# A change to a kernel

A Trainium2 kernel in Tile. Each change is traced through the code before it is run; then its result is given, and at the end why.

## The inputs

From the reference program:

~~~python
D_MODEL = 1024
BATCH = 1
SEQ = 256
DEPTH = 1
ATTN_HEADS = 8
HEAD_DIM = 64
ATTN_W = ATTN_HEADS * HEAD_DIM
MOBA_BLOCK = 256
MOBA_TOPK = 3
Q_CHUNK = 64
POOL_GROUPS = 4
POOL_GROUP_W = 128
POOL_W = POOL_GROUPS * POOL_GROUP_W
POOL_WINDOWS = (2, 4, 8, 16)
NUM_BUCKETS = 32
MAX_DISTANCE = 128
D_FF = 2816
CONV_W = 3
EPS = 1e-6
IN_W = 3 * ATTN_W + POOL_W + 2 * D_MODEL
DEPTH_2 = 2
N_HEADS = D_MODEL // HEAD_DIM
FOX_HEADS = N_HEADS // 2
SWA_HEADS = N_HEADS - FOX_HEADS
SWA_KV_HEADS = max(1, SWA_HEADS // 4)
SWA_WINDOW = 128
Q_BLOCK = 128
DSA_HEADS = N_HEADS
DSA_KV_HEADS = max(1, DSA_HEADS // 4)
IDX_HEADS = 8
IDX_DIM = 64
DSA_TOPK_MAX = 256
N_EXPERTS = 8
TOP_K = 2
D_FF_EXPERT = 1408
ROPE_THETA = 10000.0
NORM_EPS = 1e-6
N_EVEN = (DEPTH_2 + 1) // 2
N_ODD = DEPTH_2 // 2
EVEN_SPLITS = (FOX_HEADS * HEAD_DIM, FOX_HEADS * HEAD_DIM, FOX_HEADS * HEAD_DIM, FOX_HEADS,
               SWA_HEADS * HEAD_DIM, SWA_KV_HEADS * HEAD_DIM, SWA_KV_HEADS * HEAD_DIM)
def setup_inputs(seed=0):
    out = dict(first_inputs(seed))
    for name, value in second_inputs(seed + 1).items():
        if name != "x":
            out[name + "_2"] = value
    return out
def setup_inputs(seed=0):
    import zlib
    import numpy as np
    out = dict(_drawn_inputs(seed))
    spreads = {}
    factors = {'ada_b': 2.79,
     'norm1_g': 8.0,
     'q_norm_g': 8.0,
     'k_norm_g': 8.0,
     'rel_bias': 7.348,
     'pool_scale': 8.0,
     'w_branch_attn': 4.063,
     'norm2_g': 7.323,
     'conv_b': 8.0,
     'e_norm_mix_2': 4.575,
     'e_norm_ffn_2': 2.937,
     'e_sinks_2': 19.398,
     'o_norm_mix_2': 3.042,
     'o_router_b_2': 55.936,
     'o_norm_ffn_2': 8.0}
    for name, (base, spread) in spreads.items():
        noise = np.random.default_rng([zlib.crc32(name.encode()), seed]).standard_normal(out[name].shape)
        drawn = base * np.exp(spread * noise) if base else spread * noise
        out[name] = __import__('jax').numpy.asarray(drawn.astype(out[name].dtype))
    for name, factor in factors.items():
        out[name] = (out[name] * factor).astype(out[name].dtype)
    return out
~~~

## The kernel

This version passes the check below. Parts that the changes do not touch are left out, as marked.

~~~python
from contextlib import ExitStack, nullcontext
import numpy as np
import concourse.bass as bass
import concourse.tile as tile
from concourse import mybir
from concourse._compat import with_exitstack
F32 = mybir.dt.float32
F32R = mybir.dt.float32r
I32 = mybir.dt.int32
AF = mybir.ActivationFunctionType
OP = mybir.AluOpType
AX = mybir.AxisListType
T = 256
# ... lines 14 to 18 left out
    at = 0
# ... lines 20 to 29 left out
    at = 0
# ... lines 31 to 45 left out
MOE_UP = _moe_up_chunks()
MOE_DN = [(k0, min(2, 11 - k0)) for k0 in range(0, 11, 2)]
class Stream:
# ... lines 49 to 54 left out
        self.raw, self.parts = {}, {}
# ... lines 56 to 59 left out
            t = self.k.wp.tile([128, 2048], F32, name="raw", bufs=self.n_raw)
# ... lines 61 to 72 left out
    def split_hi(self, n=1):
        if self.open is None:
            if self.n_s == min(len(self.ws), self.n_w + self.n_split):
                return
            i = self.ws[self.n_s]
            self.open = [self.take(i), self.plan[i][-1], 0, 0]
            self.parts[i] = self.k.split_tiles(self.n_split)
        raw, f, at, done = self.open
        if at == done:
            self.open[2] = f if n == 1 else min(f, at + f // n)
            self.k.split_hi(raw, *self.parts[self.ws[self.n_s]], slice(at, self.open[2]))
    def split_lo(self):
        if self.open is None:
            return
        raw, f, at, done = self.open
        self.k.split_lo(raw, *self.parts[self.ws[self.n_s]], slice(done, at))
        self.open[3] = at
        if at == f:
            self.open = None
            self.n_s += 1
            self.load()
# ... lines 94 to 97 left out
        for _ in range(n):
# ... lines 99 to 103 left out
    def next(self, key, ahead=None, finish=True):
# ... lines 105 to 113 left out
class Kernel:
# ... lines 115 to 118 left out
        self.wp = pool("weights")
# ... lines 120 to 125 left out
    def order(self, name):
        e = mybir.EngineType
        m = {"p": e.PE, "v": e.DVE, "a": e.Activation, "s": e.SP, "g": e.Pool}
        o = ORDER[name]
        return self.tc.manual_schedule(engines={m[c] for c in o}) if o else nullcontext()
    def big(self, dt=F32):
        return self.ap.tile([128, 2, T], dt, name="b", bufs=N_BIG)
    def psum(self):
        return self.pp.tile([128, 2, 256], F32, name="ps", bufs=8)
# ... lines 135 to 142 left out
    def split_tiles(self, bufs):
        return tuple(self.wp.tile([128, 2048], F32R, name=name, bufs=bufs) for name in ("whi", "wlo"))
    def split_hi(self, raw, hi, lo, c):
        self.nc.scalar.activation(hi[:, c], raw[:, c], AF.Copy)
    def split_lo(self, raw, hi, lo, c):
        self.nc.vector.tensor_tensor(lo[:, c], raw[:, c], hi[:, c].bitcast(F32), op=OP.subtract)
    def split(self, src, scale=None):
# ... lines 150 to 164 left out
    def parts(w, kt, n):
# ... lines 166 to 176 left out
    def gemm_t(self, key, h, kt, n=256):
        return self.whole(self.gemm_t_steps(key, h, kt, n))
    def gemm_t_steps(self, key, h, kt, n=256, fine=False):
# ... lines 180 to 211 left out
    def gemm_n_steps(self, key, h, fine=False):
# ... lines 213 to 233 left out
    def narrow_weight(self, name):
        nc = self.nc
        raw = self.big()[:, 0, :64]
        nc.gpsimd.dma_start(raw, self.d[name])
        hi = self.cp.tile([128, 64], F32R, name=name + "_hi")
        lo = self.cp.tile([128, 64], F32R, name=name + "_lo")
        nc.scalar.activation(hi, raw, AF.Copy)
        nc.vector.tensor_tensor(lo, raw, hi.bitcast(F32), op=OP.subtract)
        return hi, lo
# ... lines 243 to 259 left out
    def ada_finish(self):
# ... lines 261 to 264 left out
        layer, g, _, (row,) = self.ada_full
# ... lines 266 to 273 left out
        nc.vector.tensor_tensor(self.mod[layer][:, g * 16:g * 16 + 16].rearrange("p (g j) -> p g j", g=4),
                                pt[:, :, 0:128:32].rearrange("p j g -> p g j"),
                                self.cols[:, o:o + 16].rearrange("p (g j) -> p g j", g=4), op=OP.add)
    def mods(self, layer, i):
        return self.mod[layer][:, i * 8:i * 8 + 8]
    def rstd(self, ps, shape, first=None):
        nc = self.nc
        y, a = self.big(), self.big()
        y, a = y[shape], a[shape]
        nc.scalar.activation(y, ps, AF.Ln, bias=self.eps)
        nc.scalar.activation(y, y, AF.Exp, scale=-0.5)
        nc.scalar.activation(a, y, AF.Square)
        if first is not None:
            nc.vector.tensor_tensor(first, first, y, op=OP.mult)
        nc.vector.scalar_tensor_tensor(a, ps, EPS, a, op0=OP.add, op1=OP.mult)
        if first is not None:
            nc.vector.scalar_tensor_tensor(first, a, 3.0, first, op0=OP.subtract, op1=OP.mult)
        nc.vector.scalar_tensor_tensor(y, a, 3.0, y, op0=OP.subtract, op1=OP.mult)
        return y
    def table(self, name):
        self.nc.scalar.preload_act_table_set(name)
    def gain(self, name):
        o = _COLS[name][0] - _COLS["n1"][0]
        return self.gains[:, o:o + 8]
    def norm_begin(self, gain, layer=None, scale_i=None):
        nc = self.nc
        n = self.nrm = {"ms": self.psum(), "sq": {}, "xg": {}}
        n["gs"] = self.gain(gain)
        if layer is not None:
            n["gs"] = self.sp.tile([128, 8], F32, name="gs", bufs=2)
            nc.vector.scalar_tensor_tensor(n["gs"], self.mods(layer, scale_i), 1.0, self.gain(gain),
                                           op0=OP.add, op1=OP.mult)
    def norm_feed(self, i):
        nc, n = self.nc, self.nrm
        n["sq"][i], n["xg"][i] = self.big(), self.big()
        nc.scalar.activation(n["sq"][i], self.x[i], AF.Square)
        for j in range(2):
            k = 2 * i + j
            nc.vector.tensor_scalar(n["xg"][i][:, j], self.x[i][:, j], n["gs"][:, k:k + 1], None, op0=OP.mult)
    def norm_sum_first(self, k):
        n = self.nrm
        if k % 2 == 0:
            n["sq"][k // 2] = self.big()
        self.nc.scalar.activation(n["sq"][k // 2][:, k % 2], self.x[k // 2][:, k % 2], AF.Square)
        self.norm_sum(k)
    def norm_first(self):
        nc, n = self.nc, self.nrm
        r = self.rstd(n["ms"][:, 0], (slice(None), 0))
        xr = []
        for i in range(4):
            xr.append(self.big())
            nc.vector.tensor_tensor(xr[i], self.x[i], r[:, None, :].to_broadcast([128, 2, T]), op=OP.mult)
        self.S.split(1)
        self.S.ada(2)
        self.ada_finish()
        gs = self.sp.tile([128, 8], F32, name="gs", bufs=2)
        nc.vector.scalar_tensor_tensor(gs, self.mods(0, 1), 1.0, self.gain("n1"), op0=OP.add, op1=OP.mult)
        shift = self.mods(0, 0)
        hh, hl = [], []
        for i in range(4):
            th, tl = self.big(F32R), self.big(F32R)
            hh.append(th)
            hl.append(tl)
            for j in range(2):
                k = 2 * i + j
                nc.scalar.activation(th[:, j], xr[i][:, j], AF.Identity, scale=gs[:, k:k + 1], bias=shift[:, k:k + 1])
                nc.vector.tensor_scalar(xr[i][:, j], xr[i][:, j], gs[:, k:k + 1], shift[:, k:k + 1], op0=OP.mult,
                                        op1=OP.add)
                nc.vector.tensor_tensor(tl[:, j], xr[i][:, j], th[:, j].bitcast(F32), op=OP.subtract)
        return hh, hl
    def norm_sum(self, k, first=0):
        n = self.nrm
        self.nc.tensor.matmul(n["ms"][:, 0], self.ones_d, n["sq"][k // 2][:, k % 2], start=k == 2 * first,
                              stop=k == 7)
    def norm_end(self, layer, shift_i, full=False):
        nc, n = self.nc, self.nrm
        shift = self.mods(layer, shift_i)
        hh, hl, hf = [], [], n["xg"]
        r = self.rstd(n["ms"][:, 0], (slice(None), 0), hf[0][:, 0])
        for i in range(4):
            th, tl, tf = self.big(F32R), self.big(F32R), hf[i]
# ... lines 355 to 361 left out
            else:
                nc.vector.tensor_tensor(tf, tf, r[:, None, :].to_broadcast([128, 2, T]), op=OP.mult)
                for j in range(2):
                    self.shift_split(th[:, j], tl[:, j], tf[:, j], shift[:, 2 * i + j:2 * i + j + 1])
        if full:
            for i in range(4):
                for j in range(2):
# ... lines 369 to 371 left out
                    else:
                        nc.vector.tensor_scalar(hf[i][:, j], hf[i][:, j], shift[:, k:k + 1], None, op0=OP.add)
        return (hh, hl, hf) if full else (hh, hl)
    def shift_split(self, hi, lo, src, shift):
        nc = self.nc
        nc.scalar.activation(hi, src, AF.Identity, bias=shift)
        nc.vector.scalar_tensor_tensor(lo, src, shift, hi.bitcast(F32), op0=OP.add, op1=OP.subtract)
    def residual(self, k, ps, gate):
        x = self.x[k // 2][:, k % 2]
        self.nc.vector.scalar_tensor_tensor(x, ps, gate[:, k:k + 1], x, op0=OP.mult, op1=OP.add)
    def acc_begin(self):
        self.acc = [self.psum() for _ in range(4)]
    def acc_add(self, key, act, first, ahead=None):
        self.whole(self.acc_steps(key, act, first, ahead))
    def acc_steps(self, key, act, first, ahead=None, fine=False):
        hi, lo = self.parts(self.S.next(key, ahead), 2, 1024)
        for m in range(8):
            c = slice(m * 128, m * 128 + 128)
# ... lines 390 to 392 left out
            if fine and m in (1, 5):
                self.S.split_part(2)
            if fine and m in (1, 3, 5):
                yield
    def acc_end(self, key, act, gate, n_ada):
        S = self.S
        hi, lo = self.parts(S.next(key, 2), 2, 1024)
        S.split_hi()
        for i in range(4):
            for m in (2 * i, 2 * i + 1):
                c = slice(m * 128, m * 128 + 128)
# ... lines 404 to 408 left out
            self.norm_feed(i)
            if SUM2 and i == 1:
                sq = self.nrm["sq"]
                self.nc.vector.tensor_tensor(sq[1], sq[0], sq[1], op=OP.add)
# ... lines 413 to 415 left out
        S.split_lo()
        if n_ada:
            S.ada(1, True)
        self.norm_sum(4)
        self.norm_sum(5)
        if n_ada:
            S.ada(1, True)
        self.norm_sum(6)
        self.norm_sum(7)
        if n_ada:
            S.ada(n_ada - 2, True)
# ... lines 427 to 431 left out
    HALVES = ((0, slice(0, 128)), (1, slice(128, 384)))
    def attend(self, q, k, v, add, pair, sink=None, after=None):
        nc = self.nc
        ps = self.scores(self.psum(), q, k)
        if callable(add):
            add = add()
        yield
        p = self.sp.tile([128, 384], F32, name="prob", bufs=N_PROB)
        mn, sm = self.tiny(), self.tiny()
        for t, c in self.HALVES:
            nc.vector.tensor_tensor_reduce(out=p[:, c], in0=ps[:, c], in1=add[t], op0=OP.add, op1=OP.min,
                                           scale=1.0, scalar=3e38, accum_out=mn[:, t:t + 1])
        if sink is not None:
            nc.vector.tensor_scalar(mn, mn, sink, None, op0=OP.min)
        for t, c in self.HALVES:
            nc.scalar.activation(p[:, c], p[:, c], AF.Exp, bias=mn[:, t:t + 1], scale=-1.0,
# ... lines 448 to 453 left out
        if sink is not None:
            nc.vector.tensor_tensor(sm, sm, e, op=OP.add)
# ... lines 456 to 460 left out
        pt = self.psum().rearrange("p a b -> p (a b)")
        for i in range(3):
            nc.tensor.transpose(pt[:, i * 128:i * 128 + 128], p[:, i * 128:i * 128 + 128], self.const("ident"))
        pts = self.sp.tile([128, 384], F32, name="probt", bufs=N_PROBT)
        nc.scalar.activation(pts, pt[:, 0:384], AF.Copy)
        pair.append((v, pts))
        yield
        if after:
            ps = self.psum()
            for t, (c, w) in enumerate(((0, 256), (128, 128))):
                for s, (vs, ps_t) in enumerate(pair):
# ... lines 472 to 474 left out
    def weave(self, heads, pieces):
        running, h, p, done, piece = [], 0, 0, 0, None
        while h < len(heads) or p < len(pieces) or running:
            for g in list(running):
                if next(g, "end") == "end":
                    running.remove(g)
                    done += 1
            if h < len(heads) and p >= heads[h][0]:
                g = heads[h][1]()
                next(g)
                running.append(g)
                h += 1
            if piece is None and p < len(pieces) and done >= pieces[p][0]:
                piece = pieces[p][1]()
            if piece is not None and next(piece, "end") == "end":
                piece = None
                p += 1
    def pair_out(self):
        nc = self.nc
        res, pairs = ([], []), {}
        def pair(j):
            return pairs.setdefault(j, [])
        def after(j):
            def f(ps):
                if j % 2 == 0:
                    res[0].append(self.big(F32R))
                    res[1].append(self.big(F32R))
                th, tl = res[0][-1][:, j % 2], res[1][-1][:, j % 2]
                nc.scalar.activation(th, ps[:, 0], AF.Copy)
                nc.vector.tensor_tensor(tl, ps[:, 0], th.bitcast(F32), op=OP.subtract)
            return f
        return res, pair, after
    def setup(self):
# ... lines 508 to 510 left out
        self.table("silu_and_others")
        self.S.load()
        self.x = [self.ap.tile([128, 2, T], F32, name=f"x{i}") for i in range(4)]
# ... lines 514 to 517 left out
        self.ones_d = self.cp.tile([128, 128], F32, name="ones_d")
        nc.vector.memset(self.ones_d, 1.0 / 1024)
# ... lines 520 to 524 left out
        nc.vector.tensor_copy(self.cb.rearrange("p a b c -> p (a b) c"), sc[:, :, None].to_broadcast([128, 16, 32]))
    def rope_tables(self):
        nc, d = self.nc, self.d
        pos_i = self.big(I32)[:, 0]
        nc.gpsimd.dma_start(pos_i, bass.AP(tensor=d["pos"].tensor, offset=d["pos"].offset, ap=[[0, 128], [1, T]]))
        pos = self.big()
# ... lines 531 to 534 left out
        nc.vector.tensor_scalar(kk, ang, float(np.float32(1 / (2 * np.pi))), magic, op0=OP.mult, op1=OP.add)
# ... lines 536 to 539 left out
        for c in (c1, c2, c3):
            nc.vector.scalar_tensor_tensor(ang, kk, -c, ang, op0=OP.mult, op1=OP.add)
# ... lines 542 to 544 left out
        self.sin = self.cp.tile([128, T], F32, name="sin")
        self.cos = self.cp.tile([128, T], F32, name="cos")
        self.sinq = self.cp.tile([128, T], F32, name="sinq")
        self.cosq = self.cp.tile([128, T], F32, name="cosq")
        nc.scalar.activation(kk, ang, AF.Abs)
        nc.scalar.activation(self.sin, ang, AF.Sin)
        nc.scalar.activation(self.cos, kk, AF.Sin, bias=self.half_pi, scale=-1.0)
        nc.vector.tensor_scalar(self.sinq, self.sin, -0.125, None, op0=OP.mult)
        nc.vector.tensor_scalar(self.cosq, self.cos, -0.125, None, op0=OP.mult)
    def rope(self, ps, q=False, n=2):
        nc = self.nc
        cos, sin = (self.cosq, self.sinq) if q else (self.cos, self.sin)
        a, b = self.big()[:, :n], self.big()[:, :n]
        bc = lambda t: t[:, None, :].to_broadcast([128, n, T])
        nc.vector.tensor_tensor(b, ps[:, :n], bc(sin), op=OP.mult)
        nc.vector.tensor_tensor(a, ps[:, :n], bc(cos), op=OP.mult)
        def turn():
            pr = self.psum()[:, :n]
            nc.tensor.matmul(pr, self.const("rot"), b, start=True, stop=True)
            nc.vector.tensor_tensor(a, a, pr, op=OP.add)
        self.late.append(turn)
        return a
    def t5_table(self):
# ... lines 568 to 571 left out
        oh = self.sp.tile([33, 384], F32, name="prob", bufs=N_PROB)
        nc.gpsimd.dma_start(oh, d["onehot"])
        ps = self.psum().rearrange("p a b -> p (a b)")
        nc.tensor.matmul(ps[:8, :384], rb, oh, start=True, stop=True)
        tab = self.sp.tile([8, 384], F32, name="prob", bufs=N_PROB)
# ... lines 577 to 580 left out
    def t5_begin(self):
        nc, dt = self.nc, self.t5
        self.bias_rev = []
        for g in range(4):
            rev = self.big()
# ... lines 586 to 588 left out
    def t5_end(self):
        nc = self.nc
        self.bias = []
        for rev in self.bias_rev:
            ps = self.psum()
            nc.tensor.matmul(ps, self.const("flip"), rev, start=True, stop=True)
            nc.scalar.activation(rev, ps, AF.Copy)
            self.bias.append(rev)
    def pool_bands(self):
# ... lines 598 to 600 left out
        for g in range(4):
            raws.append(self.big())
            nc.sync.dma_start(raws[-1], d["band"][g])
        for g2 in range(2):
            t = self.big()
# ... lines 606 to 609 left out
    def pool_bands_end(self):
        nc = self.nc
        self.band = []
        for raw in self.band_raw:
            b = self.big(F32R)
            nc.vector.tensor_copy(b, raw)
            self.band.append(b)
    def copy_out(self, ps, scale=1.0):
        t = self.big()
        self.nc.scalar.activation(t, ps, AF.Copy, scale=scale)
        return t
    def layer1(self):
        nc, x, S = self.nc, self.x, self.S
# ... lines 623 to 630 left out
        def qk_norm(i, ps):
            sq = self.big()
            nc.scalar.activation(sq, ps, AF.Square)
            def end():
                ms = self.psum()
                nc.tensor.matmul(ms, self.const("blk"), sq, start=True, stop=True)
                r = self.rstd(ms, (slice(None),))
# ... lines 638 to 649 left out
        def pool_piece(g2):
            ps = self.psum()
# ... lines 652 to 658 left out
            m = self.big()
# ... lines 660 to 663 left out
        def pool_w_piece():
            wh, wl = S.next(("pool_w", 0))
            for g2 in range(2):
                ps = self.psum()
                th, tl = self.big(F32R), self.big(F32R)
                for g in range(2):
                    gg = 2 * g2 + g
                    c = slice(gg * 128, gg * 128 + 128)
                    self.mm3(ps[:, g], wh[:, c], wl[:, c], pl[0][g2][:, g], pl[1][g2][:, g], True, True)
                for g in range(2):
                    sc = self.col("ps", 2 * g2 + g)
                    nc.scalar.activation(th[:, g], ps[:, g], AF.Copy, scale=sc)
                    nc.vector.scalar_tensor_tensor(tl[:, g], ps[:, g], sc, th[:, g].bitcast(F32), op0=OP.mult,
                                                   op1=OP.subtract)
                p2[0].append(th)
                p2[1].append(tl)
                yield
        qk_norm(0, *self.gemm_t2((("w_in", 0),), h))
        self.whole(qk_piece(2))
# ... lines 683 to 688 stand in the diff
            def mk(hd=hd):
                j, s = hd // 2, hd % 2
                b = slice(64 * s, 64 * s + 64)
                bias = self.bias[j]
                return self.attend(qk[j // 2][b, j % 2], qk[2 + j // 2][b, j % 2],
                                   [vn[hd // 4][:, t, (hd % 4) * 64:(hd % 4) * 64 + 64] for t in range(2)],
                                   (bias[:, s, 128:256], bias[:, s, :]), pair(j), after=after(j) if s else None)
            heads.append((0 if hd < 4 else 4, mk))
        pieces = [lambda: qk_piece(1), lambda: qk_piece(3), lambda: v_piece(1), lambda: p_piece(0),
                  lambda: pool_piece(0), lambda: p_piece(1), lambda: pool_piece(1), pool_w_piece]
        pieces += [lambda i=i: g_piece(i) for i in range(8)]
        self.weave(heads, [(0, f) for f in pieces])
        self.table("silu_and_others")
        for i in (4, 5, 6, 7, 0, 1, 2, 3):
            nc.scalar.activation(g_sb[i], g_sb[i], AF.Tanh, scale=0.5)
        self.table("natural_log_exp_and_others")
        t1 = []
        for i in range(2):
            for j, ps in enumerate(self.gemm_t(("wbp", i), p2, 4, 512)):
                t = g_sb[4 + 2 * i + j]
                nc.vector.scalar_tensor_tensor(t, t, 1.0, ps, op0=OP.add, op1=OP.mult)
                t1.append(t)
        m = []
        for i in range(2):
            for j, ps in enumerate(self.gemm_t(("wba", i), att, 4, 512)):
                t = g_sb[2 * i + j]
                nc.vector.scalar_tensor_tensor(t, t, 1.0, ps, op0=OP.add, op1=OP.mult)
                nc.vector.tensor_tensor(t, t, t1[2 * i + j], op=OP.add)
                m.append(self.split(t, 0.5))
        self.norm_begin("n2", 0, 4)
# ... lines 719 to 723 left out
    def ffn(self, h, names, gate, conv, begin):
        nc, S = self.nc, self.S
        self.table("silu_and_others")
        def dwconv(ps, base):
            y = self.big()
            cw = lambda tap, j: self.col("cw", tap * 44 + base + j)
            for j in range(2):
                nc.scalar.activation(y[:, j], ps[:, j], AF.Identity, scale=cw(2, j), bias=self.col("cb", base + j))
                nc.vector.scalar_tensor_tensor(y[:, j, 1:], ps[:, j, :T - 1], cw(1, j), y[:, j, 1:], op0=OP.mult,
                                               op1=OP.add)
                nc.vector.scalar_tensor_tensor(y[:, j, 2:], ps[:, j, :T - 2], cw(0, j), y[:, j, 2:], op0=OP.mult,
                                               op1=OP.add)
            return y
        prev = None
        for i in range(11):
            if i == 0:
                pg, pv = self.gemm_t2(((names[0], 0), (names[1], 0)), h)
                S.split(FFN_FIRST)
# ... lines 742 to 745 left out
            g = dwconv(pg, 2 * i) if conv else self.big()
# ... lines 747 to 756 left out
            if i == 10:
                self.table("natural_log_exp_and_others")
# ... lines 759 to 763 left out
    def even(self):
        nc = self.nc
        h = self.norm_end(1, 0)
        fq, fk, fv, sq = {}, {}, {}, {}
# ... lines 768 to 770 left out
        ps = self.gemm_narrow(*self.fgl_w, h)
        ft = self.sp.tile([8, T], F32, name="narrow")
        nc.vector.tensor_scalar(ft, ps[:8, 0], self.col("fb")[:8], None, op0=OP.add)
        fv[0] = self.copy_out(self.gemm_n(("e_in", 4), h))
        pt = self.psum()
# ... lines 776 to 778 left out
        e, u, l, r = (self.tiny(16) for _ in range(4))
        nc.vector.tensor_copy(f, pt[:, 0, :16])
        nc.scalar.activation(e, f, AF.Abs)
        nc.scalar.activation(e, e, AF.Exp, scale=-1.0)
        nc.vector.tensor_scalar(u, e, 1.0, None, op0=OP.add)
# ... lines 784 to 788 left out
        nc.vector.tensor_tensor(l, l, e, op=OP.add)
# ... lines 790 to 793 left out
        def fq_piece():
            fq[1] = self.copy_out((yield from self.gemm_t_steps(("e_in", 1), h, 8, fine=FINE))[0], -0.125)
            pc = self.psum()
# ... lines 797 to 799 left out
            nc.vector.tensor_tensor(cum[:, 8:16], cum[:, 8:16], pc[:, 0, 16:24], op=OP.add)
# ... lines 801 to 804 left out
        def skv_piece():
            ps, = yield from self.gemm_t_steps(("e_in", 8), h, 8, fine=FINE)
            svt = self.big()
            nc.scalar.activation(svt[:, 0], ps[:, 1], AF.Copy)
            self.sk = self.rope(ps[:, 0:1], n=1)
            pt = self.psum()
# ... lines 811 to 813 left out
            nc.scalar.activation(svt[:, 1], pt[:, 0], AF.Copy)
            self.sv = svt[:, 1]
        def sq_piece(i):
            sq[i] = self.rope((yield from self.gemm_t_steps(("e_in", 6 + i), h, 8, fine=FINE))[0], q=True)
        att, pair, after = self.pair_out()
        def fox_bias(hd):
            def f_():
                pb = self.psum()
                for t in range(2):
                    w = 256 - 128 * t
                    nc.tensor.matmul(pb[:, 0, 256 - w:256],
                                     f[:, t * 8 + hd:t * 8 + hd + 1].to_broadcast([128, 128]), tri[:, 0:w],
                                     start=t == 0, stop=t == 1)
                add = self.sp.tile([128, 384], F32, name="fbias", bufs=2)
                nc.vector.scalar_tensor_tensor(add[:, 0:128], pb[:, 0, 0:128], cum[:, hd:hd + 1], mc[:, 128:256],
                                               op0=OP.subtract, op1=OP.add)
                nc.vector.scalar_tensor_tensor(add[:, 128:384], pb[:, 0, :], cum[:, 8 + hd:9 + hd], mc,
                                               op0=OP.subtract, op1=OP.add)
                return add[:, 0:128], add[:, 128:384]
            return f_
        heads = []
        for hd in range(8):
            def mk(hd=hd):
                j, s = hd // 2, hd % 2
                b = slice(64 * s, 64 * s + 64)
                return self.attend(fq[j // 2][b, j % 2], fk[j // 2][b, j % 2],
                                   [fv[hd // 4][:, t, (hd % 4) * 64:(hd % 4) * 64 + 64] for t in range(2)],
                                   fox_bias(hd), pair(j), after=after(j) if s else None)
            heads.append((1 if hd < 4 else 3, mk))
        for j in range(4):
            for s in range(2):
                def mk(j=j, s=s):
                    b = slice(64 * s, 64 * s + 64)
                    return self.attend(sq[j // 2][b, j % 2], self.sk[b, 0],
                                       [self.sv[:, t * 128 + 64 * s:t * 128 + 64 * s + 64] for t in range(2)],
                                       (mw[:, 128:256], mw), pair(4 + j), after=after(4 + j) if s else None,
# ... lines 850 to 854 left out
        def out_piece(i):
            if i == 0:
                self.norm_begin("en2", 1, 4)
                self.acc_begin()
            yield from self.acc_steps(("e_out", i), (att[0][i], att[1][i]), i == 0, 2 if FINE else None, FINE)
        pieces = [(0, fq_piece), (0, fk_piece), (0, fv_piece), (0, skv_piece), (0, lambda: sq_piece(0)),
                  (0, lambda: sq_piece(1)), (0, flush)]
        pieces += [(4 * (i + 1), lambda i=i: out_piece(i)) for i in range(3)]
        self.weave(heads, pieces)
        self.acc_end(("e_out", 3), (att[0][3], att[1][3]), self.mods(1, 2), N_FILL)
        return self.norm_end(1, 3)
    def odd(self):
# ... lines 867 to 873 left out
        ps = self.gemm_narrow(*self.iw_w, h)
        it = self.sp.tile([8, T], F32, name="narrow")
        nc.vector.tensor_scalar(it, ps[:8, 0], float(np.float32(8 ** -0.5 * 64 ** -0.5)), None, op0=OP.mult)
        kvq = {"v": self.copy_out(self.gemm_n(("o_in", 3), h))}
        pt = self.psum()
# ... lines 879 to 885 left out
        def index_head(hd):
            b = slice(64 * (hd % 2), 64 * (hd % 2) + 64)
            j = hd // 2
            ps = self.scores(self.psum(), iq[j // 2][b, j % 2], ik[b, 0])
            yield
            r = self.sp.tile([128, 384], F32, name="prob", bufs=N_PROB)
            nc.scalar.activation(r, ps[:, 0:384], AF.Relu)
            for t, c in self.HALVES:
# ... lines 894 to 896 left out
                else:
                    nc.vector.scalar_tensor_tensor(score[:, c], r[:, c], w, score[:, c], op0=OP.mult, op1=OP.add)
        def select(t):
# ... lines 900 to 910 left out
            nc.vector.tensor_tensor(sel[:, c], sel[:, c], m, op=OP.add)
# ... lines 912 to 918 left out
        att, pair, after = self.pair_out()
        heads = []
        for j in range(8):
            for s in range(2):
                def mk(j=j, s=s):
                    a = j // 4
                    b = slice(64 * s, 64 * s + 64)
                    kv = 2 * a + s
                    return self.attend(kvq[j // 2][b, j % 2], kvq["k"][b, a],
                                       [kvq["v"][:, t, kv * 64:kv * 64 + 64] for t in range(2)],
                                       (sel[:, 0:128], sel[:, 128:384]), pair(j), after=after(j) if s else None)
# ... lines 930 to 933 left out
        def out_piece(i):
            if i == 0:
                self.norm_begin("on2", 2, 4)
                self.acc_begin()
            yield from self.acc_steps(("o_out", i), (att[0][i], att[1][i]), i == 0, 2 if FINE else None, FINE)
        pieces = [(0, lambda: q_piece(2)), (0, lambda: q_piece(3)), (0, flush)]
        pieces += [(4 * (i + 1), lambda i=i: out_piece(i)) for i in range(3)]
        self.weave(heads, pieces)
        self.acc_end(("o_out", 3), (att[0][3], att[1][3]), self.mods(2, 2), 0)
        return self.norm_end(2, 3, full=True)
    def route(self, h):
# ... lines 945 to 949 left out
        ps = self.gemm_narrow(*self.rw_w, (hh, hl))
        lt = self.sp.tile([8, T], F32, name="narrow")
        nc.vector.tensor_scalar(lt, ps[:8, 0], self.col("rb")[:8], None, op0=OP.add)
        turned = []
        for t in range(2):
            for half in range(2):
                ps = self.psum().rearrange("p a (b c) -> p (a b) c", c=128)
# ... lines 957 to 961 left out
            if t == 0:
                pt = self.psum()
# ... lines 964 to 970 left out
        top, r1, r2, tmp = (self.tiny(16) for _ in range(4))
        g, e = self.tiny(4), self.tiny(2)
        cs = [slice(8 * t, 8 * t + 8) for t in range(2)]
# ... lines 974 to 982 left out
        pc = self.psum()
# ... lines 984 to 993 left out
        res, pieces = self.gather(0, 0)
        pieces.pop(0)()
# ... lines 996 to 1002 left out
        nc.vector.tensor_scalar(g[:, 0:2], e, 1.0, None, op0=OP.add)
        nc.vector.reciprocal(g[:, 0:2], g[:, 0:2])
        nc.vector.tensor_tensor(g[:, 2:4], g[:, 0:2], e, op=OP.mult)
        gb = lambda i: g[:, i:i + 2, None].to_broadcast([128, 2, 8])
# ... lines 1007 to 1009 left out
        nc.vector.tensor_tensor(comb, comb, tmp, op=OP.add)
        self.table("silu_and_others")
# ... lines 1012 to 1015 left out
        nc.vector.tensor_tensor(cnt, tot[:, 0:8], tot[:, 8:16], op=OP.add)
        mx = self.sp.tile([1, 1], F32, name="mx")
        nc.vector.tensor_reduce(out=mx, in_=cnt, axis=AX.X, op=OP.max)
        self.most = self.sp.tile([1, 1], I32, name="most")
        nc.vector.tensor_copy(self.most, mx)
        return res, pieces
    def gather(self, pair, over):
        nc = self.nc
        pos = self.pos[over]
        res = {"xg": [], "back": []}
        pm = self.big(F32R)
        ohs = self.big(F32R)
        def begin():
            for e in range(2):
                for t in range(2):
                    i = t * 8 + 2 * pair + e
                    nc.vector.tensor_scalar(pm[:, t, e * 128:e * 128 + 128], self.const("iota"), pos[:, i:i + 1],
                                            None, op0=OP.is_equal)
        def rows(k):
            ps = self.psum()
            for part in range(2):
                for t in range(2):
                    src = self.hn[part][2 * t + k // 4].rearrange("p a b -> p (a b)")
                    nc.tensor.matmul(ps[:, part], src[:, (k % 4) * 128:(k % 4) * 128 + 128], pm[:, t, :],
                                     start=t == 0, stop=t == 1)
            g = self.big(F32R)
            if k % 2 == 0:
                nc.scalar.activation(g, ps, AF.Copy)
            else:
                nc.vector.tensor_copy(g, ps)
            res["xg"].append(g)
        def back_begin():
            res["pw"] = self.big()
            for e in range(2):
                for t in range(2):
                    i = t * 8 + 2 * pair + e
                    nc.vector.tensor_scalar(res["pw"][:, e, t * 128:t * 128 + 128], self.const("iota"),
                                            pos[:, i:i + 1], self.comb[:, i:i + 1], op0=OP.is_equal, op1=OP.mult)
        def back(e):
            pw = res["pw"][:, e]
            pt = self.psum()[:, 0]
            for t in range(2):
                nc.tensor.transpose(pt[:, t * 128:t * 128 + 128], pw[:, t * 128:t * 128 + 128], self.const("ident"))
            w = self.sp.tile([128, 1], F32, name="slot_w", bufs=4)
            nc.vector.tensor_reduce(out=w, in_=pt, axis=AX.X, op=OP.add)
            oh = ohs[:, e]
            nc.vector.tensor_scalar(oh, pt, 0.0, None, op0=OP.is_gt)
            res["back"].append((w, oh))
        pieces = [begin] + [lambda k=k: rows(k) for k in range(7)] + [back_begin, lambda: rows(7)]
        pieces += [lambda e=e: back(e) for e in range(2)]
        return res, pieces
    def expert(self, e, xg, w, fetch, fill_up, fill_dn):
        nc = self.nc
        s = slice((e % 2) * 128, (e % 2) * 128 + 128)
        ht = [None] * 11
        late = []
        def fill(q, n):
            for _ in range(n):
                if q:
                    q.pop(0)()
        def turn(a, c0, wd):
            def f():
                pt = self.psum().rearrange("p a b -> p (a b)")
                for j in range(wd // 128):
                    nc.tensor.transpose(pt[:, j * 128:j * 128 + 128], a[:, j * 128:j * 128 + 128],
                                        self.const("ident"))
                hi, lo = (self.big(F32R).rearrange("p a b -> p (a b)") for _ in range(2))
                nc.scalar.activation(hi[:, :wd], pt[:, :wd], AF.Copy)
                nc.vector.tensor_tensor(lo[:, :wd], pt[:, :wd], hi[:, :wd].bitcast(F32), op=OP.subtract)
                for j in range(wd // 128):
                    ht[c0 // 128 + j] = (hi[:, j * 128:j * 128 + 128], lo[:, j * 128:j * 128 + 128])
            return f
        for c, (c0, wd) in enumerate(MOE_CC):
            pg, pu = self.psum().rearrange("p a b -> p (a b)"), self.psum().rearrange("p a b -> p (a b)")
            for ps, name in ((pg, "eg"), (pu, "eu")):
                for i, (cc, _, _, k0, nk, _) in enumerate(MOE_UP):
                    if cc != c:
                        continue
                    hi, lo = self.parts(fetch((name, e, i)), nk, wd)
                    for k in range(nk):
                        x = xg[k0 + k]
                        self.mm3(ps[:, :wd], x[:, 0, s], x[:, 1, s], hi[:, k], lo[:, k], k0 + k == 0, k0 + k == 7)
                if name == "eg":
                    fill(late, 1)
                fill(fill_up, 1)
            a = self.sp.tile([128, 384], F32, name="prob", bufs=N_PROB)
            nc.scalar.activation(a[:, :wd], pg[:, :wd], AF.Silu)
            nc.vector.tensor_tensor(a[:, :wd], a[:, :wd], pu[:, :wd], op=OP.mult)
            late.append(turn(a, c0, wd))
        fill(fill_up, 100)
        py = [self.psum().rearrange("p a b -> p (a b)") for _ in range(2)]
        for i, (k0, nk) in enumerate(MOE_DN):
            hi, lo = self.parts(fetch(("ed", e, i)), nk, 1024)
            for k in range(nk):
                for n in range(2):
                    c = slice(n * 512, n * 512 + 512)
                    self.mm3(py[n], ht[k0 + k][0], ht[k0 + k][1], hi[:, k, c], lo[:, k, c], k0 + k == 0, k0 + k == 10)
            fill(late, 1)
# ... lines 1114 to 1119 stand in the diff
            nc.scalar.activation(hi, py[n], AF.Copy, scale=w)
            nc.vector.scalar_tensor_tensor(lo, py[n], w, hi.bitcast(F32), op0=OP.mult, op1=OP.subtract)
            y.append((hi, lo))
        return y
    def scatter(self, ys, back):
        nc, gate = self.nc, self.mods(2, 5)
        def piece(i):
            ps = self.psum()
            for m in range(2):
                d0 = (2 * i + m) % 4 * 128
                n = (2 * i + m) // 4
                for e in range(2):
                    for part in range(2):
                        nc.tensor.matmul(ps[:, m], ys[e][n][part][:, d0:d0 + 128], back[e][1],
                                         start=e == 0 and part == 0, stop=e == 1 and part == 1)
            for m in range(2):
                self.residual(2 * i + m, ps[:, m], gate)
        return [lambda i=i: piece(i) for i in range(4)]
    def up_ap(self, name, e, i):
        _, _, wd, _, nk, off = MOE_UP[i]
        a = self.d[name]
        return bass.AP(tensor=a.tensor, offset=a.offset + e * 1024 * 1408 + off,
                       ap=[[nk * wd, 128], [1, nk * wd]]), nk * wd
    def dn_ap(self, e, i):
        k0, nk = MOE_DN[i]
        a = self.d["ed"]
        return bass.AP(tensor=a.tensor, offset=a.offset + e * 1024 * 1408 + k0 * 128 * 1024,
                       ap=[[nk * 1024, 128], [1, nk * 1024]]), nk * 1024
    def moe(self, h):
        nc, tc = self.nc, self.tc
        with self.order("route"):
            res, pieces = self.route(h)
        for f in pieces:
            f()
        fill = []
        for pair in range(4):
            cur, ys = res, []
            more = []
            for e in range(2):
# ... lines 1159 to 1198 stand in the diff
            nc.vector.tensor_tensor(y, y, r[:, None, :].to_broadcast([128, 2, T]), op=OP.mult)
            nc.sync.dma_start(self.out[:, 2 * i:2 * i + 2, :], y)
    def plan(self):
        d = self.d
        ada = [[("ada", (l, g, kt), d[f"ada{l}"][g, kt], 2048) for g in range(3) for kt in range(8)]
               for l in range(3)]
        w = lambda name, i: ("w", (name, i), d[name][i], d[name].shape[-1])
        plan = []
        def put(ws, between=(), first=0, every=1, fill=(), at=0):
            between = list(between)
            for n, item in enumerate(ws):
                if n == at:
                    plan.extend(("fill",) + x[1:] for x in fill)
                if between and n >= first and (n - first) % every == 0:
                    plan.append(between.pop(0))
                plan.append(item)
            assert not between, len(between)
        l1 = [w("w_in", i) for i in (0, 2, 4, 1, 3, 5, 6, 7)] + [("w", ("pool_w", 0), d["pool_w"], 512)]
        l1 += [w("w_in", i) for i in range(8, 16)]
        l1 += [w("wbp", i) for i in range(2)] + [w("wba", i) for i in range(2)]
        plan += [("fill",) + x[1:] for x in ada[0][:6]] + l1[:1] + [("fill",) + x[1:] for x in ada[0][6:8]]
# ... lines 1220 to 1223 left out
        put([w("e_in", i) for i in (0, 2, 4, 1, 3, 5, 8, 6, 7)] + [w("e_out", i) for i in range(4)],
            fill=ada[1][24 - n:], at=2)
# ... lines 1226 to 1228 left out
        put(o1, fill=ada[2][24 - n:], at=2)
        for e in range(8):
            for c in range(4):
                for name in ("eg", "eu"):
                    for i, m in enumerate(MOE_UP):
                        if m[0] == c:
                            plan.append(("w", (name, e, i)) + self.up_ap(name, e, i))
            for i in range(len(MOE_DN)):
                plan.append(("w", ("ed", e, i)) + self.dn_ap(e, i))
# ... lines 1238 to 1246 left out
        return out
    def run(self):
        nc = self.nc
        S = self.S = Stream(self, self.plan(), N_RAW, N_SPLIT)
        with self.order("main"):
            with self.order("start"):
                self.setup()
                self.rope_tables()
                self.table("natural_log_exp_and_others")
                self.gains = self.cp.tile([128, 56], F32, name="gains")
                nc.vector.tensor_scalar(self.gains, self.col("n1", 0, 56), -0.5, None, op0=OP.mult)
                self.norm_begin("n1")
                S.ada(5)
                self.t5_table()
                for k in range(8):
                    self.norm_sum_first(k)
# ... lines 1263 to 1271 stand in the diff
            self.ffn(h, ("e_fg", "e_fu", "e_fd"), self.mods(1, 5), False, lambda: self.norm_begin("on1", 2, 1))
# ... lines 1273 to 1280 stand in the diff
N_BIG = 37
N_PROB = 4
N_PROBT = 3
N_FILL = 5
SUM2 = False
FIRST_AHEAD = 3
FFN_FIRST = 2
FINE = True
FALLBACK = True
FALLBACK_AT = 128
@with_exitstack
def fused(ctx, tc, d, out):
    Kernel(ctx, tc, d, out).run()
def _cols_of(v):
    return np.asarray(v).reshape(-1, 128).T
def _by_cols(w, n=256):
# ... lines 1297 to 1307 left out
def _consts():
# ... lines 1309 to 1338 left out
    t = np.arange(T)
    band = np.zeros((4, 128, 2, T), f)
    invc = np.zeros((4, T), f)
    for g, w in enumerate(POOL_WINDOWS):
        count = np.minimum(t + 1, w)
        invc[g] = f(1) / count.astype(f)
        s = np.arange(T)[:, None]
        full = ((s <= t) & (s > t - w)).astype(f) - count * (s == t)
        band[g] = full.reshape(2, 128, T).transpose(1, 0, 2)
    return c, onehot, band, invc
def _layout(a):
    d = {}
    d["xT"] = np.ascontiguousarray(a["x"][0].T.reshape(8, 128, T).transpose(1, 0, 2))
# ... lines 1352 to 1360 left out
    for name, src in (("n1", "norm1_g"), ("n2", "norm2_g"), ("en1", "e_norm_mix_2"), ("en2", "e_norm_ffn_2"),
                      ("on1", "o_norm_mix_2"), ("on2", "o_norm_ffn_2"), ("fn", "final_norm_2")):
# ... lines 1363 to 1376 left out
    for l, name in enumerate(("ada_w", "e_ada_w_2", "o_ada_w_2")):
# ... lines 1378 to 1389 left out
    d["e_fgl"] = _narrow(np.ascontiguousarray(w[:, 1536:1544]))
# ... lines 1391 to 1399 left out
    d["o_iw"] = _narrow(np.ascontiguousarray(iw))
    d["o_out"] = _by_rows(a["o_w_out_2"][0][swap2])
    d["rw"] = _narrow(a["o_router_w_2"][0])
    for name, src in (("eg", "o_exp_gate_2"), ("eu", "o_exp_up_2")):
        w = a[src][0].reshape(8, 8, 128, 1408)
        parts = [[w[e, k0:k0 + nk, :, c0:c0 + wd].transpose(1, 0, 2).reshape(-1)
                  for _, c0, wd, k0, nk, _ in MOE_UP] for e in range(8)]
        d[name] = np.concatenate([p for e in parts for p in e])
    w = a["o_exp_down_2"][0].reshape(8, 11, 128, 1024)
    d["ed"] = np.concatenate([w[e, k0:k0 + nk].transpose(1, 0, 2).reshape(-1) for e in range(8) for k0, nk in MOE_DN])
    return d
def kernel(**inputs):
# ... lines 1412 to 1417 left out
    out = nc.dram_tensor("out_0", (128, 8, T), F32, kind="ExternalOutput").ap()
# ... lines 1419 to 1422 left out
    return np.ascontiguousarray(y.transpose(1, 0, 2).reshape(1024, T).T)[None]
~~~

## The check

Each version is built for the chip and then run in the instruction-level simulator with its race detector on. The run must end, and the outputs must be finite and agree with the reference within bounds. A version can fail by a data race, a semaphore race, a deadlock, NaN or inf, wrong values, a read of memory that it has not written, or a refusal by the build. The simulator fills memory that was never written with NaN and refuses most reads of bytes that still belong to an earlier tile. Tile gives a tile its slot at its first write; tiles of one tag take their slots in the order in which the code first writes them, while other ready work may be reordered; a deadlock over slots is found when the kernel is built.

## Change 1, to the kernel above

~~~diff
--- before.py
+++ after.py
@@ -683,6 +683,7 @@
         self.whole(v_piece(0))
         self.t5_end()
         self.pool_bands_end()
+        self.fgl_w, self.iw_w, self.rw_w = (self.narrow_weight(name) for name in ("e_fgl", "o_iw", "rw"))
         att, pair, after = self.pair_out()
         heads = []
         for hd in range(8):
@@ -1114,6 +1115,9 @@
             if i:
                 fill(fill_dn, 2)
         fill(fill_dn, 100)
+        return py, w
+    def rows_out(self, py, w):
+        nc = self.nc
         y = []
         for n in range(2):
             hi, lo = (self.big(F32R).rearrange("p a b -> p (a b)") for _ in range(2))
@@ -1159,40 +1163,52 @@
                 if e == 1 and pair < 3:
                     res, more = self.gather(pair + 1, 0)
                     more.pop(0)()
-                ys.append(self.expert(2 * pair + e, cur["xg"], cur["back"][e][0], self.S.next, fill, more))
-            fill = self.scatter(ys, cur["back"])
-        for f in fill:
-            f()
-        if FALLBACK:
-            most = nc.values_load(self.most[0:1, 0:1])
-            with tc.If(most > FALLBACK_AT):
-                def fetch(key):
-                    ap, f = self.dn_ap(*key[1:]) if key[0] == "ed" else self.up_ap(*key)
-                    raw = self.wp.tile([128, 2048], F32, name="raw", bufs=N_RAW)
-                    nc.sync.dma_start(raw[:, :f], ap)
-                    parts = self.split_tiles(N_SPLIT)
-                    self.split_hi(raw, *parts, slice(0, f))
-                    self.split_lo(raw, *parts, slice(0, f))
-                    return parts
-                for pair in range(4):
-                    cur, pieces = self.gather(pair, 1)
-                    for f in pieces:
-                        f()
-                    ys = [self.expert(2 * pair + e, cur["xg"], cur["back"][e][0], fetch, [], []) for e in range(2)]
-                    for f in self.scatter(ys, cur["back"]):
-                        f()
-    def final(self):
+                py = self.expert(2 * pair + e, cur["xg"], cur["back"][e][0], self.S.next, fill, more)
+                if pair < 3 or e == 0:
+                    ys.append(self.rows_out(*py))
+            if pair < 3:
+                fill = self.scatter(ys, cur["back"])
+        with self.order("final"):
+            ys.append(self.rows_out(*py))
+            self.table("natural_log_exp_and_others")
+            if FALLBACK:
+                self.overflow()
+            self.final(self.scatter(ys, cur["back"]))
+    def overflow(self):
+        nc, tc = self.nc, self.tc
+        most = nc.values_load(self.most[0:1, 0:1])
+        with tc.If(most > FALLBACK_AT):
+            def fetch(key):
+                ap, f = self.dn_ap(*key[1:]) if key[0] == "ed" else self.up_ap(*key)
+                raw = self.wp.tile([128, 2048], F32, name="raw", bufs=N_RAW)
+                nc.sync.dma_start(raw[:, :f], ap)
+                parts = self.split_tiles(N_SPLIT)
+                self.split_hi(raw, *parts, slice(0, f))
+                self.split_lo(raw, *parts, slice(0, f))
+                return parts
+            for pair in range(4):
+                cur, pieces = self.gather(pair, 1)
+                for f in pieces:
+                    f()
+                ys = [self.rows_out(*self.expert(2 * pair + e, cur["xg"], cur["back"][e][0], fetch, [], []))
+                      for e in range(2)]
+                for f in self.scatter(ys, cur["back"]):
+                    f()
+    def final(self, updates):
         nc = self.nc
         self.norm_begin("fn")
         n = self.nrm
-        for i in range(4):
-            self.norm_feed(i)
-            if i == 0:
-                self.table("natural_log_exp_and_others")
-            else:
+        for i, f in enumerate(updates):
+            f()
+            n["sq"][i], n["xg"][i] = self.big(), self.big()
+            nc.scalar.activation(n["sq"][i], self.x[i], AF.Square)
+            if i:
                 nc.vector.tensor_tensor(n["sq"][0], n["sq"][0], n["sq"][i], op=OP.add)
         for j in range(2):
             nc.tensor.matmul(n["ms"][:, 0], self.ones_d, n["sq"][0][:, j], start=j == 0, stop=j == 1)
+        for k in range(8):
+            nc.vector.tensor_scalar(n["xg"][k // 2][:, k % 2], self.x[k // 2][:, k % 2], n["gs"][:, k:k + 1], None,
+                                    op0=OP.mult)
         r = self.rstd(n["ms"][:, 0], (slice(None), 0))
         for i in range(4):
             y = n["xg"][i]
@@ -1263,9 +1279,6 @@
                 S.ada(1)
             self.nsink = self.cp.tile([128, 8], F32, name="nsink")
             nc.vector.tensor_scalar(self.nsink, self.col("sink", 0, 8), -1.0, None, op0=OP.mult)
-            self.fgl_w = self.narrow_weight("e_fgl")
-            self.iw_w = self.narrow_weight("o_iw")
-            self.rw_w = self.narrow_weight("rw")
             h = self.layer1()
             self.ffn(h, ("w_up", "w_up2", "w_down"), self.mods(0, 5), True, lambda: self.norm_begin("en1", 1, 1))
             h = self.even()
@@ -1273,8 +1286,6 @@
             h = self.odd()
         with self.order("moe"):
             self.moe(h)
-        with self.order("final"):
-            self.final()
 ORDER = {'main': 'a', 'start': 'p', 'route': 'a', 'moe': '', 'final': 'a'}
 N_RAW = 5
 N_SPLIT = 3
~~~

### Trace

1. The hunks, in order.
- `layer1`: the three `narrow_weight` calls now stand after `pool_bands_end`. Each takes one tile of tag "b" (`bufs=N_BIG`, 37), two F32R tiles in `cp`, a GpSimd DMA, a ScalarE copy and a VectorE subtract.
- `expert`: returns `py, w`; the PSUM evacuation becomes `rows_out` (4 "b" tiles, reads two "ps" banks).
- `moe`: the last expert's `rows_out`, the table load, the fallback and `final` move under `order("final")`; pair 3's scatter is handed to `final`.
- `overflow`: the old `If` body as a method, now traced before pair 3's scatter. Tags "b", "ps", "raw", "whi", "wlo", "prob", "slot_w".
- `final`: scatter piece, Square and add per i; the `xg` multiplies come after the two sum matmuls. `ms` is one "ps" tile.
- `run`: the three `narrow_weight` calls and the `final` block are removed.

2. Moved `narrow_weight`. Are the names written before their first read? `fgl_w` is read in `even`, `iw_w` in `odd`, `rw_w` in `route`; `run` calls all three after `layer1`. The generator has exactly three names and is unpacked on the spot. Each `raw` is written by the DMA, read by the copy and the subtract, then released. It holds one "b" slot briefly and depends on nothing in the attention. Live "b" tiles here: `h` 8, `bias` 4, `band` 4, two `qk`, one `vn`, plus a few in left-out lines, about 20 of 37. Under order 'a' the copy waits for the DMA, whose slot is freed by instructions earlier in code order. The subtract reads `raw` and `hi`, both from partition 0, so the same quadrant. Closed by that count.

3. `rows_out` split. For pair 0..2 and for pair 3, e=0, `rows_out(*py)` follows `expert` at once, the same instruction sequence as before. `py` in `moe` is the tuple `(py, w)`, and `*py` fills `(py, w)`. For pair 3, e=1 the condition `pair < 3 or e == 0` is false; the call comes under `order("final")` with `ys`, `cur`, `py` still those of pair 3. So `ys` has two entries when `scatter` indexes `ys[e][n][part]`. `fill`: the scatter of pair 2 is consumed by expert 6 through `fill(fill_up, 1)`, which empties the list within the first two chunks, and `if pair < 3` makes no new one. No scatter is lost or doubled.

4. Order of the residual updates. Before: pairs 0..3 of the main path, then the fallback's four pairs. After: pairs 0..2, the fallback, then pair 3. Each is `x = ps*gate + x`. Does the fallback read `x`? `gather` reads `self.hn`, `self.pos[over]`, `self.comb`; `expert` reads `xg` and weights; only `residual` touches `x`. The sum changes by rounding order at most. `overflow` binds its own local `cur` and `ys`, so the `scatter(ys, cur["back"])` after it sees pair 3 of the main path.

5. "b" slots held across the `If`. The `If` is scheduled as one unit, so tiles written before it and read after it keep their slots throughout. New holders: `ys` of pair 3, 2 experts × 2 halves × (hi, lo) = 8 tiles, and `ohs` of pair 3, since `back[e][1]` is `ohs[:, e]`: 1 tile. Also held is `self.hn`: `hn[part][2*t + k//4]` has index 0..3 for 2 parts, 8 operands each flattened as `p (a b)` to 512 columns, the shape of `big`. It feeds a matmul beside the F32R `pm`. The line that allocates `hn` is left out; the shape points to tag "b". It is read by `rows(k)` of every pair up to pair 3, so it stays live inside the `If`. Held from outside: 9 for certain, 17 with `hn`.

6. "b" slots inside the `If`, pair 0. `gather`: `pm` 1, `xg` 8, `pw` 1, `ohs` 1. `pm` and `pw` are free after `rows(7)` and `back(1)`. That leaves `xg` 8 and `ohs` 1. Expert 0: the plan loops `for c in range(4)`, 1408 columns in widths up to 384 (3×384+256), so `turn` runs four times, 2 tiles each: `ht` takes 8. All of them are live together? The tiles of chunks 0..2 are written during the up phase, before any down matmul. Chunk 3's `turn` runs at `fill(late, 1)` after down step i=0 (k 0, 1); chunk 0 covers k 0..2 and is still read at i=1. For e=0, `xg` stays live for expert 1: 8+1+8 = 17, and 17+17 = 34 ≤ 37. `rows_out` then writes 4 tiles after the down matmuls stop, when `ht` is free: 17+9+4 = 30.

7. Expert 1 of pair 0. Live: outside 17, `ohs` 1, expert 0's `ys` 4 (read only by `scatter`, after expert 1), `xg` 8: total 30. `turn(0)` is issued after "eg" of chunk 1: 32. `turn(1)` after "eg" of chunk 2: 34. `turn(2)` after "eg" of chunk 3: 36, with `xg` still needed for "eu" of chunk 3. After that `xg` is released: 28. `turn(3)` brings 30, then `rows_out`. The peak is 36 of 37. Pairs 1 and 2 repeat it; in pair 3 `hn` is freed only as the block ends. At the boundary of pairs, the next gather needs `pm`, `xg`, `pw`, `ohs` = 11 while the old `ys` 8 and `ohs` 1 await `scatter`: 17+9+11 = 37, but `scatter` is earlier in code order and needs only "ps", so it frees them. The old peak was 27. The margin is now one slot.

8. Is another "b" tile live across the `If`? `comb`, `pos` and `tmp` come from `tiny` or left-out lines; `h` of `route` is read before the experts. Nothing printed adds one. Pair 3's `xg` and expert 7's `ht` are released once expert 7 ends, before the `If`. `slot_w` (`bufs=4`): the main `w` tiles are last read in `rows_out`, which precedes `overflow`, so the fallback has all four.

9. PSUM. `py` of expert 7 is evacuated before the `If`. `ms` is named in `norm_begin("fn")` and first written by the matmul with `start=j == 0`, after the four scatter pieces. Each piece uses one bank with groups m=0 and m=1 in sequence: group 0 ends before group 1's start clears the bits, and the data stays for `residual`. At most five banks of eight.

10. `final`. Trip i=0: piece 0 updates `x[0]` (k 0, 1), Square into `sq[0]`. Trips 1..3: `x[i]` updated, squared, added into `sq[0]`. `piece(i)` writes k = 2i, 2i+1, that is `x[i]`, so each Square sees finished data. The two matmuls sum both halves: all 8 chunks. The `xg` tiles are written for k=0..7 before `y = n["xg"][i]` is read; slots come at first write, so naming them early costs nothing. "b" here: 9+4+4+2 = 19. `gs` is `gain("fn")`, a per-partition fp32 scalar. The table load precedes the `If`; the Silu inside needs another set, and the Trainium skill, "ScalarE activation tables: per-element evaluation and per-set limits", states that the back end places loads per block, so `Ln` after the `If` gets its load.

11. `order("final")` is now nested in `order("moe")`, whose entry is '' and gives `nullcontext`. The `If` now lies inside a manual schedule on ScalarE; how the builder treats that is not printed, and code order on that engine is consistent with the counts above.

12. Weighing. No unwritten read, race or value fault appears. The riskiest new point is the nine "b" tiles held across `tc.If`, peak 36 against `N_BIG = 37`, closed by the release of `xg` after the last "eu" matmul; one unseen holder more than the margin would give a slot deadlock at build. The `If` under a manual schedule is the second risk. A pass is forecast, narrowly.

Verdict before the run: it passes the check (chance of passing: 62 in 100).

### Result

The version deadlocked.

~~~text
DeadlockException: Deadlock detected!
Tile b_13491 (needed by I-13490, BassTileConditionalBlock from kernel.py::1180) is waiting for a slot of tag 'b' (without tag= or offset=, a tile's tag is its name) of pool 'acts' (bufs=37); only 17 of that tag's slots are held (by b_12063, b_13055, b_13056, b_13059, b_13060, b_13474, b_13475, b_13478, b_13479, b_9512, b_9513, b_9516, b_9517, b_9520, b_9521, b_9524, b_9525), but this control-flow block can't start until as many are free as its body uses.
If the tiles on a line above must be live at the same time, raise bufs= for their tag or give some of them another tag.
  line 1430, in kernel: with tile.TileContext(nc) as tc:
~~~

## Why change 1 failed

Another version passed the same check. Against the failing version (the hunks that bear on the fault; one other is left out):

~~~diff
--- before.py
+++ after.py
@@ -1168,13 +1168,20 @@
                     ys.append(self.rows_out(*py))
             if pair < 3:
                 fill = self.scatter(ys, cur["back"])
-        with self.order("final"):
-            ys.append(self.rows_out(*py))
-            self.table("natural_log_exp_and_others")
-            if FALLBACK:
-                self.overflow()
-            self.final(self.scatter(ys, cur["back"]))
-    def overflow(self):
+        ys.append(self.rows_out(*py))
+        sq = [self.big() for _ in range(4)]
+        for i, f in enumerate(self.scatter(ys, cur["back"])):
+            f()
+            self.squares(sq, i)
+        if FALLBACK:
+            self.overflow(sq)
+        self.final(sq[0])
+    def squares(self, sq, i):
+        nc = self.nc
+        nc.scalar.activation(sq[i], self.x[i], AF.Square)
+        if i:
+            nc.vector.tensor_tensor(sq[0], sq[0], sq[i], op=OP.add)
+    def overflow(self, sq):
         nc, tc = self.nc, self.tc
         most = nc.values_load(self.most[0:1, 0:1])
         with tc.If(most > FALLBACK_AT):
~~~

The build reports that the `tc.If(most > FALLBACK_AT)` block cannot get its slots of tag 'b'. The deciding rule comes from the message: a control-flow block does not start until as many slots are free as its body uses.

The change calls `self.overflow()` before `self.final(self.scatter(ys, cur["back"]))`. Pair 3's `ys` (2 experts × 2 halves × hi, lo = 8 tiles) and its `ohs` (1 tile) are read only by that scatter, which comes after the block. With eight older tiles, `b_9512` to `b_9525` (likely `self.hn`, read inside the block), 17 slots are held and 37 − 17 = 20 are free. The message implies that the body needs more than 20. The nine tiles cannot be released before the block ends, and the block cannot start: a cycle.

In the original kernel the same `If` stood after `for f in fill: f()`, so those nine were already released.

The passing version runs `self.scatter(ys, cur["back"])` before `self.overflow(sq)`. The nine tiles have their last reader before the block. The eight older tiles and at most the four `sq` tiles passed to `overflow` stay held: at most 8 + 4 = 12 held, at least 25 free. That cures the fault. What `overflow` does with `sq` is not printed; the norm sum has to be redone there, since the fallback updates `x`.

On a chip. The build stops while the instructions are being ordered, so no program exists and nothing reaches a chip.

The trace in hindsight. Step 5 counted the 17 holders that the message lists. Step 7 went wrong: "The peak is 36 of 37." It assumed that the body takes slots as they come free, needing 19 against 20 free, and step 12 closed the risk on that. Step 6 applied the same wrong test in "17+17 = 34 ≤ 37". Step 12 expected a deadlock only from an unseen holder; the message lists none beyond the 17. The message demands the body's whole need at entry, and that need exceeds 20.

The 19 was itself best-case. Step 7 set aside the pair boundary, 9 + 11 = 20 in the body, which leaves no slot spare. The builder's own count of the body's need is not printed. The block also starts as a unit with `hn` counted as held, so "in pair 3 `hn` is freed" gives no relief at entry. The printed code showed the room shrinking from 29 to 20 slots around an unchanged body; a margin of one, resting on an unchecked assumption about how the block gets its slots, did not support a pass. The second risk, the `If` under `order("final")`, is absent from the passing version and not run alone.

To carry over. When a change moves a `tc.If` block ahead of the last reader of tiles of a shared tag, and that reader cannot be reordered ahead of the block, those tiles stay held across the block and can keep it from starting: weigh them against `bufs` and the body's whole need at entry, not against its peak of live tiles. A best-case peak within a slot or two of `bufs` is not a closed check.
